# A change to a kernel

A Trainium2 kernel in Tile for eight cores. Each change is traced through the code before it is run; then its result is given, and at the end why.

## The inputs

From the reference program:

~~~python
D_MODEL = 1024
BATCH = 1
SEQ = 1024
DEPTH = 1
MIX_WIDTH = D_MODEL
HEAD_DIM = 64
N_HEADS = (MIX_WIDTH // 2) // HEAD_DIM
N_KV_HEADS = 2
ATTN_WIDTH = N_HEADS * HEAD_DIM
KV_WIDTH = N_KV_HEADS * HEAD_DIM
CONV_CH = MIX_WIDTH - ATTN_WIDTH
CONV_GROUPS = CONV_CH // HEAD_DIM
CONV_W = 31
IN_WIDTH = ATTN_WIDTH + 2 * KV_WIDTH + 2 * CONV_CH
Q_BLOCK = 128
GRID_W = 64
ROPE_THETA = 10000.0
ROPE_AXIS_DIM = HEAD_DIM // 2
N_KEYS = 128
N_EXPERTS = N_KEYS * N_KEYS
PEER_HEADS = 8
PEER_DQ = 256
PEER_TOPK = 16
TOKEN_CHUNK = 128
EPS = 1e-6
kernel_name = "hybrid_conv_gqa_peer_encoder"
_drawn_inputs = setup_float32
def setup_float32(seed: int = 0) -> dict:
    key = jax.random.key(0)
    ks = jax.random.split(key, 16)
    f32 = jnp.float32
    nrm = lambda k, shp, sc: jax.random.normal(k, shp, f32) * sc
    return {
        "x": nrm(ks[0], (BATCH, SEQ, D_MODEL), 1.0),
        "norm1_g": 1.0 + nrm(ks[1], (D_MODEL,), 0.02),
        "w_in": nrm(ks[2], (D_MODEL, IN_WIDTH), D_MODEL ** -0.5),
        "q_norm_g": 1.0 + nrm(ks[3], (HEAD_DIM,), 0.02),
        "k_norm_g": 1.0 + nrm(ks[4], (HEAD_DIM,), 0.02),
        "conv_dw": nrm(ks[5], (CONV_W, 1, CONV_CH), CONV_W ** -0.5),
        "conv_b": nrm(ks[6], (CONV_CH,), 0.01),
        "conv_ln_g": 1.0 + nrm(ks[7], (CONV_CH,), 0.02),
        "conv_ln_b": nrm(ks[8], (CONV_CH,), 0.01),
        "w_out": nrm(ks[9], (MIX_WIDTH, D_MODEL), MIX_WIDTH ** -0.5),
        "norm2_g": 1.0 + nrm(ks[10], (D_MODEL,), 0.02),
        "peer_wq": nrm(ks[11], (D_MODEL, PEER_HEADS * PEER_DQ), D_MODEL ** -0.5),
        "peer_keys": nrm(ks[12], (2, N_KEYS, PEER_DQ // 2), (PEER_DQ // 2) ** -0.5),
        "peer_u": nrm(ks[13], (N_EXPERTS, D_MODEL), D_MODEL ** -0.5),
        "peer_v": nrm(ks[14], (N_EXPERTS, D_MODEL), 0.3),
        "final_g": 1.0 + nrm(ks[15], (D_MODEL,), 0.02),
    }
def setup_float32(seed=0):
    import zlib
    import numpy as np
    out = dict(_drawn_inputs(seed))
    spreads = {}
    factors = {'norm1_g': 3.265,
     'q_norm_g': 8.0,
     'k_norm_g': 8.0,
     'conv_b': 14.269,
     'conv_ln_g': 11.79,
     'conv_ln_b': 23.676,
     'norm2_g': 9.994,
     'final_g': 8.215}
    for name, (base, spread) in spreads.items():
        noise = np.random.default_rng([zlib.crc32(name.encode()), seed]).standard_normal(out[name].shape)
        drawn = base * np.exp(spread * noise) if base else spread * noise
        out[name] = __import__('jax').numpy.asarray(drawn.astype(out[name].dtype))
    for name, factor in factors.items():
        out[name] = (out[name] * factor).astype(out[name].dtype)
    return out
def setup_inputs():
    return {k: jnp.asarray(v).astype(jnp.bfloat16) for k, v in setup_float32(0).items()}
~~~

## The kernel

This version passes the check below. Lines that stand in the diff are not repeated here, as marked.

~~~python
import math
import numpy as np
import concourse.bass as bass
from concourse import mybir
F32 = mybir.dt.float32
BF = mybir.dt.bfloat16
F16 = mybir.dt.float16
I32 = mybir.dt.int32
A = mybir.AluOpType
AF = mybir.ActivationFunctionType
AX = mybir.AxisListType
RG = [list(range(8))]
ALL = ("core_a", "core_b", "hbm")
EPS = 1e-6
PSUM = bass.MemoryType.PSUM
def input_shard_spec():
    return {
        "peer_u": (ALL, None),
        "peer_v": (ALL, None),
        "conv_dw": (None, None, ALL),
        "conv_b": (ALL,),
    }
def _rope_tables():
    t = np.arange(1024)
    inv = 10000.0 ** (-np.arange(16, dtype=np.float32) / 16)
    ar = (t // 64).astype(np.float32)[None, :] * inv[:, None]
    ac = (t % 64).astype(np.float32)[None, :] * inv[:, None]
    ang = np.concatenate([ar, ar, ac, ac], 0)
    sgn = np.concatenate([-np.ones(16), np.ones(16), -np.ones(16), np.ones(16)])[:, None]
    cos, sin = np.cos(ang), np.sin(ang) * sgn
    return (
        np.concatenate([cos, cos], 0).astype(np.float32),
        np.concatenate([sin, sin], 0).astype(np.float32),
    )
def kernel(tc, ins, outs):
    nc = tc.nc
    V, S, G, T, Y = nc.vector, nc.scalar, nc.gpsimd, nc.tensor, nc.sync
    x = ins["x"][0]
    out = outs[0][0]
    def bcast(out_ap, in_ap, pattern):
        with tc.collective(replica_groups=RG, shared_outs=[out_ap], sems=1) as cc:
            (r,) = cc.sems
            n = cc.remote_dma_broadcast_einops(out_ap, in_ap, remote_sem=r, **pattern)
            cc.wait_inc(r, n, acquire=[out_ap])
    def reduce_scatter(out_ap, in_ap, pattern):
        with tc.collective(replica_groups=RG, shared_outs=[out_ap], shared_ins=[in_ap], sems=1) as cc:
            (r,) = cc.sems
            n = cc.remote_dma_broadcast_einops(out_ap, in_ap, remote_sem=r, reduce=pattern, op=A.add)
            cc.wait_inc(r, n, acquire=[out_ap], acquire_for_writing=[in_ap])
    ypid = Y.partition_id()
    vpid = V.partition_id()
# ... lines 52 to 58 stand in the diff
        gF = pers.tile([128, 1024], BF, name="gF")
        id16 = pers.tile([128, 128], F16, name="id16")
        idb = pers.tile([128, 128], BF, name="idb")
        mhalf = pers.tile([128, 1], F32, name="mhalf")
        qT = pers.tile([128, 16, 128], F16, name="qT")
        V.memset(mhalf[:], -0.5)
        S.preload_act_table_set("natural_log_exp_and_others")
        epsc = pers.tile([128, 1], F32, name="epsc")
        V.memset(epsc[:], EPS)
        epsq = pers.tile([128, 1], F32, name="epsq")
        V.memset(epsq[:], EPS * EPS)
        with (
            tc.tile_pool(name="A", bufs=1) as ap,
            tc.tile_pool(name="Aw", bufs=2) as aw,
            tc.tile_pool(name="Aps", bufs=8, space=PSUM) as pb,
# ... lines 74 to 96 stand in the diff
            wt = ap.tile([128, 16], BF, name="wt")
# ... lines 98 to 153 stand in the diff
                V.tensor_scalar_mul(wp[:, k, 0:128], wraw[:, k, 0:128], g1[:, k:k + 1])
            wpv = wp[:, :, 0:128].rearrange("p k (b h i) -> p k b h i", h=2, i=16)
# ... lines 156 to 237 stand in the diff
                        T.matmul(ps_s[:], lhsT=qa[0:64, i * 128:(i + 1) * 128], rhs=ka[0:64, NS[m]], start=True, stop=True)
                        V.reduce_max(out=mx[:, 2 * i + m:2 * i + m + 1], in_=ps_s[:], axis=AX.X)
                mxv = mx[:].rearrange("p (i m) -> p i m", m=2)[:, 4 * n:4 * n + 4, :]
                V.tensor_tensor(mxv[:, :, 0:1], mxv[:, :, 0:1], mxv[:, :, 1:2], A.max)
                V.tensor_scalar_mul(nm[:, 4 * n:4 * n + 4].unsqueeze(2), mxv[:, :, 0:1], -1.0 / 64)
                ps_m = bank("ps_m")
# ... lines 244 to 263 stand in the diff
                    T.matmul(ps_st[:], lhsT=ka[0:65, j * 128:(j + 1) * 128], rhs=qa[0:65, NS[n]], start=True, stop=True)
                    PT = aw.tile([128, 512], BF, name="PT")
# ... lines 266 to 320 stand in the diff
                for d in range(4):
                    for k in range(8):
                        T.matmul(ps_q[:, d * 128:d * 128 + 128], lhsT=wq[:, k, (c * 4 + d) * 128:(c * 4 + d + 1) * 128],
                                 rhs=hnT[:, k, :], start=(k == 0), stop=(k == 7))
                S.copy(qT[:, 4 * c:4 * c + 4, :], ps_q[:].rearrange("p (d t) -> p d t", d=4))
            for c in range(2):
                ps_x = bank("ps_x")
                for k in range(4):
                    T.transpose(ps_x[:, k * 128:(k + 1) * 128], x1T[:, 4 * c + k, :], id32[:])
                V.tensor_copy(x1[:, c * 512:c * 512 + 512], ps_x[:])
        with (
            tc.tile_pool(name="B", bufs=1, reuse_waits="tile") as bp,
            tc.tile_pool(name="Bw", bufs=2, reuse_waits="tile") as bw,
            tc.tile_pool(name="Bps", bufs=2, space=PSUM, reuse_waits="tile") as ps_h_pool,
            tc.tile_pool(name="Bps2", bufs=2, space=PSUM, reuse_waits="tile") as ps_w_pool,
            tc.tile_pool(name="Bps3", bufs=2, space=PSUM, reuse_waits="tile") as ps_b_pool,
        ):
            Vt = bp.tile([128, 16, 1024], BF, name="Vt")
            Y.dma_start(out=Vt[:], in_=ins["peer_v"][:, :].rearrange("(i p) d -> p i d", p=128))
            Gt = bp.tile([128, 8, 16, 128], BF, name="Gt", tag="Gt")
            iot = bp.tile([128, 128], I32, name="iot")
            G.iota(iot[:], pattern=[[1, 128]], base=0, channel_multiplier=0)
            code = bp.tile([128, 54], I32, name="code")
            blocks = [(0, 1, 16, 0), (1, 1, 8, 16), (2, 2, 5, 24), (4, 4, 3, 34), (8, 8, 1, 46)]
            for a0, na, nb, o in blocks:
                G.iota(code[:, o:o + na * nb], pattern=[[16, na], [1, nb]], base=16 * a0, channel_multiplier=0)
            ioa = bp.tile([128, 16, 16], BF, name="ioa")
            G.iota(ioa[:], pattern=[[1, 16], [0, 16]], base=0, channel_multiplier=0, allow_small_or_imprecise_dtypes=True)
            ioj = bp.tile([128, 128, 16], BF, name="ioj")
            G.iota(ioj[:], pattern=[[1, 128], [0, 16]], base=0, channel_multiplier=0, allow_small_or_imprecise_dtypes=True)
            sp = bp.tile([128, 16, 128], F32, name="sp", tag="sp")
            vt = bp.tile([128, 16, 16], F32, name="vt")
            for c in range(4):
                ps_s = ps_w_pool.tile([128, 4, 128], F32, name="ps_sc", tag="w")
                for d in range(4):
                    r = c * 4 + d
                    half, h = r // 8, r % 8
                    T.matmul(ps_s[:, d, :], lhsT=qT[:, 2 * h + half, :], rhs=keysT[:, half, :], start=True, stop=True)
                V.scalar_tensor_tensor(sp[:, 4 * c:4 * c + 4, :].bitcast(I32), ps_s[:].bitcast(I32), -128,
                                       iot[:].unsqueeze(1).broadcast_to([128, 4, 128]), A.bitwise_and, A.bitwise_or)
                for d in range(4):
                    r = c * 4 + d
                    V.max(vt[:, r, 0:8], sp[:, r, :])
                    V.match_replace(sp[:, r, :], vt[:, r, 0:8], sp[:, r, :], -3e38)
                    V.max(vt[:, r, 8:16], sp[:, r, :])
            cand = bp.tile([128, 8, 54], F32, name="cand")
            for a0, na, nb, o in blocks:
                V.tensor_tensor(cand[:, :, o:o + na * nb].rearrange("p h (a b) -> p h a b", a=na),
                                vt[:, 0:8, a0:a0 + na].unsqueeze(3).broadcast_to([128, 8, na, nb]),
                                vt[:, 8:16, 0:nb].unsqueeze(2).broadcast_to([128, 8, na, nb]), A.add)
            V.scalar_tensor_tensor(cand[:].bitcast(I32), cand[:].bitcast(I32), -256,
                                   code[:].unsqueeze(1).broadcast_to([128, 8, 54]), A.bitwise_and, A.bitwise_or)
            tp = bp.tile([128, 8, 16], F32, name="tp")
            for h in range(8):
                V.max(tp[:, h, 0:8], cand[:, h, :])
                V.match_replace(cand[:, h, :], tp[:, h, 0:8], cand[:, h, :], -3e38)
                V.max(tp[:, h, 8:16], cand[:, h, :])
            ge = bp.tile([128, 8, 16], F32, name="ge")
            V.tensor_tensor(ge[:], tp[:], tp[:, :, 0:1].broadcast_to([128, 8, 16]), A.subtract)
            S.activation(out=ge[:], in_=ge[:], func=AF.Exp)
            gz = bp.tile([128, 8], F32, name="gz")
            V.reduce_sum(out=gz[:], in_=ge[:], axis=AX.X)
            V.reciprocal(gz[:], gz[:])
            pk = bp.tile([128, 3, 128], BF, name="pk")
            V.tensor_tensor(pk[:, 2, :].rearrange("p (h k) -> p h k", h=8), ge[:],
                            gz[:].unsqueeze(2).broadcast_to([128, 8, 16]), A.mult)
            ab_i = bp.tile([128, 2, 128], I32, name="ab_i")
            tpi = tp[:].bitcast(I32).rearrange("p h k -> p (h k)")
            V.tensor_scalar(ab_i[:, 0, :], tpi, 255, 4, A.bitwise_and, A.logical_shift_right)
            V.tensor_scalar(ab_i[:, 1, :], tpi, 15, None, A.bitwise_and)
            ab = bp.tile([128, 16, 16], BF, name="ab")
            V.tensor_copy(ab[:].rearrange("p (x h) k -> p x (h k)", x=2), ab_i[:])
            ix_i = bp.tile([128, 16, 16], I32, name="ix_i")
            V.tensor_scalar(ix_i[:], vt[:].bitcast(I32), 127, None, A.bitwise_and)
            ix = bp.tile([128, 16, 16], BF, name="ix")
            V.tensor_copy(ix[:], ix_i[:])
            eq = bp.tile([128, 16, 16, 16], BF, name="eq", tag="sp")
            V.tensor_tensor(eq[:], ab[:].unsqueeze(2).broadcast_to([128, 16, 16, 16]),
                            ioa[:].unsqueeze(1).broadcast_to([128, 16, 16, 16]), A.is_equal)
            V.tensor_tensor(eq[:], eq[:], ix[:].unsqueeze(3).broadcast_to([128, 16, 16, 16]), A.mult)
            V.tensor_tensor(eq[:, :, 0:8, :], eq[:, :, 0:8, :], eq[:, :, 8:16, :], A.add)
            V.tensor_tensor(eq[:, :, 0:4, :], eq[:, :, 0:4, :], eq[:, :, 4:8, :], A.add)
            V.tensor_tensor(eq[:, :, 0:2, :], eq[:, :, 0:2, :], eq[:, :, 2:4, :], A.add)
            V.tensor_tensor(pk[:, 0:2, :].rearrange("p x (h k) -> p (x h) k", h=8), eq[:, :, 0, :], eq[:, :, 1, :], A.add)
            ps_t = ps_w_pool.tile([128, 3, 128], BF, name="ps_t", tag="w")
            for c in range(3):
                T.transpose(ps_t[:, c, :], pk[:, c, :], idb[:])
            pT = bp.tile([128, 3, 128], BF, name="pT")
            V.tensor_copy(pT[:], ps_t[:])
            wr = []
            for q in range(8):
                ts = slice(q * 16, q * 16 + 16)
# ... lines 413 to 419 stand in the diff
                    ps_w = ps_w_pool.tile([128, 4, 128], F32, name="ps_w", tag="w")
                    for t in range(4):
# ... lines 422 to 432 stand in the diff
                for n in range(2):
                    ps_h = ps_h_pool.tile([128, 512], F32, name="ps_h", tag="h")
                    for k in range(8):
                        T.matmul(ps_h[:], lhsT=UT[:, k, i * 128:(i + 1) * 128], rhs=hnA[:, 4 * n:4 * n + 4, k, :],
# ... lines 437 to 442 stand in the diff
                    V.tensor_tensor(Gt[:, q, ci, :].rearrange("p i (r t) -> p i r t", r=8),
# ... lines 444 to 467 stand in the diff
~~~

## The check

Each version is built for the chip and then run in the instruction-level simulator with its race detector on. The run must end, and the outputs must be finite and agree with the reference within bounds. A version can fail by a data race, a semaphore race, a deadlock, NaN or inf, wrong values, a read of memory that it has not written, or a refusal by the build. The simulator fills memory that was never written with NaN and refuses most reads of bytes that still belong to an earlier tile. Tile gives a tile its slot at its first write; tiles of one tag take their slots in the order in which the code first writes them, while other ready work may be reordered; a deadlock over slots is found when the kernel is built. The race detector takes semaphore waits and drains, with what follows from them, as order. Queue order serves between TensorE's matmuls and transposes, except in the row-tile case below; on another engine it does not order a compute instruction's write after an earlier compute instruction's read, whatever the distance. It also counts as data races, when nothing orders them, two engines on one PSUM bank and 32-partition quadrant, reads included; two matmuls from different row tiles of one tiling mode into one bank and quadrant; and two Pool instructions in which different Q7 cores both read or both write the same 16 partitions, the cores being counted from each operand's start partition. A wait on an engine's compute instruction covers its earlier compute instructions. Most reads of SBUF or PSUM bytes last written under another tensor's name are refused, padding included.

## Change 1, to the kernel above

~~~diff
--- before.py
+++ after.py
@@ -52,7 +52,7 @@
     kvg = Y.snap(ypid // 4)
     with tc.tile_pool(name="pers", bufs=1) as pers:
         UT = pers.tile([128, 8, 2048], BF, name="UT")
-        hnA = pers.tile([128, 8, 8, 128], F16, name="hnA")
+        hnA = pers.tile([128, 8, 8, 128], F16, name="hnA", tag="hnA")
         hnT = pers.tile([128, 8, 128], F16, name="hnT")
         x1 = pers.tile([128, 1024], F32, name="x1")
         keysT = pers.tile([128, 2, 128], BF, name="keysT")
@@ -74,23 +74,8 @@
         ):
             wraw = ap.tile([128, 8, 320], BF, name="wraw")
             wv_ = ins["w_in"][:, :].rearrange("(k p) c -> p k c", p=128)
-            Y.dma_start(out=wraw[:, :, 0:64], in_=wv_[:, :, bass.ds(ypid * 64, 64)])
-            Y.dma_start(out=wraw[:, :, 64:128], in_=wv_[:, :, bass.ds(kvg * 64 + 512, 64)])
             g1b = ap.tile([128, 8], BF, name="g1b")
             S.dma_start(out=g1b[:], in_=ins["norm1_g"][:].rearrange("(k p) -> p k", p=128))
-            xT = ap.tile([128, 8, 1024], BF, name="xT")
-            for k in range(8):
-                Y.dma_start_transpose(out=xT[:, k, :], in_=x[:, k * 128:(k + 1) * 128])
-            Y.dma_start(out=wraw[:, :, 128:192], in_=wv_[:, :, bass.ds(ypid * 64 + 768, 64)])
-            Y.dma_start(out=wraw[:, :, 192:256], in_=wv_[:, :, bass.ds(ypid * 64 + 1280, 64)])
-            Y.dma_start(out=wraw[:, :, 256:320], in_=wv_[:, :, bass.ds(kvg * 64 + 640, 64)])
-            cos_np, sin_np = _rope_tables()
-            cosd = nc.inline_tensor(cos_np)
-            sind = nc.inline_tensor(sin_np)
-            cosT = ap.tile([128, 1024], F32, name="cosT", tag="cosT")
-            sinT = ap.tile([128, 1024], F32, name="sinT", tag="sinT")
-            S.dma_start(out=cosT[:], in_=cosd[:, :])
-            S.dma_start(out=sinT[:], in_=sind[:, :])
             gqk = ap.tile([128, 1], BF, name="gqk")
             S.dma_start(out=gqk[0:64, :], in_=ins["q_norm_g"][:].unsqueeze(1))
             S.dma_start(out=gqk[64:128, :], in_=ins["k_norm_g"][:].unsqueeze(1))
@@ -98,56 +83,66 @@
             V.memset(wt[:], 0.0)
             S.dma_start(out=wt[0:64, 0:16], in_=ins["conv_dw"][0:31:2, 0, :].rearrange("m c -> c m"))
             S.dma_start(out=wt[64:128, 0:15], in_=ins["conv_dw"][1:31:2, 0, :].rearrange("m c -> c m"))
+            Y.dma_start(out=wraw[:, :, 0:64], in_=wv_[:, :, bass.ds(ypid * 64, 64)])
+            Y.dma_start(out=wraw[:, :, 64:128], in_=wv_[:, :, bass.ds(kvg * 64 + 512, 64)])
+            xT = ap.tile([128, 8, 1024], BF, name="xT")
+            for k in range(8):
+                Y.dma_start_transpose(out=xT[:, k, :], in_=x[:, k * 128:(k + 1) * 128])
+            Y.dma_start(out=wraw[:, :, 128:192], in_=wv_[:, :, bass.ds(ypid * 64 + 768, 64)])
+            Y.dma_start(out=wraw[:, :, 192:256], in_=wv_[:, :, bass.ds(ypid * 64 + 1280, 64)])
+            cos_np, sin_np = _rope_tables()
+            cosd = nc.inline_tensor(cos_np)
+            sind = nc.inline_tensor(sin_np)
+            cosT = ap.tile([128, 1024], F32, name="cosT", tag="cosT")
+            sinT = ap.tile([128, 1024], F32, name="sinT", tag="sinT")
+            Y.dma_start(out=cosT[:], in_=cosd[:, :])
+            Y.dma_start(out=sinT[:], in_=sind[:, :])
+            Y.dma_start(out=wraw[:, :, 256:320], in_=wv_[:, :, bass.ds(kvg * 64 + 640, 64)])
             cb = ap.tile([128, 1], BF, name="cb")
-            S.dma_start(out=cb[64:128, :], in_=ins["conv_b"][:].unsqueeze(1))
+            Y.dma_start(out=cb[64:128, :], in_=ins["conv_b"][:].unsqueeze(1))
             lngb = ap.tile([128, 2, 8], BF, name="lngb")
-            S.dma_start(out=lngb[64:128, 0, :], in_=ins["conv_ln_g"][:].rearrange("(s p) -> p s", p=64))
-            S.dma_start(out=lngb[64:128, 1, :], in_=ins["conv_ln_b"][:].rearrange("(s p) -> p s", p=64))
+            Y.dma_start(out=lngb[64:128, 0, :], in_=ins["conv_ln_g"][:].rearrange("(s p) -> p s", p=64))
+            Y.dma_start(out=lngb[64:128, 1, :], in_=ins["conv_ln_b"][:].rearrange("(s p) -> p s", p=64))
             g2b = ap.tile([128, 8], BF, name="g2b")
-            S.dma_start(out=g2b[:], in_=ins["norm2_g"][:].rearrange("(k p) -> p k", p=128))
+            Y.dma_start(out=g2b[:], in_=ins["norm2_g"][:].rearrange("(k p) -> p k", p=128))
             for h in range(2):
                 Y.dma_start_transpose(out=keysT[:, h, :], in_=ins["peer_keys"][h])
             for k in range(8):
                 Y.dma_start_transpose(out=UT[:, k, :], in_=ins["peer_u"][:, k * 128:(k + 1) * 128])
             wo = ap.tile([128, 8, 1024], BF, name="wo")
-            S.dma_start(out=wo[0:64], in_=ins["w_out"][0:512].rearrange("(s p) d -> p s d", p=64))
-            S.dma_start(out=wo[64:128], in_=ins["w_out"][512:1024].rearrange("(s p) d -> p s d", p=64))
+            Y.dma_start(out=wo[64:128], in_=ins["w_out"][512:1024].rearrange("(s p) d -> p s d", p=64))
+            Y.dma_start(out=wo[0:64], in_=ins["w_out"][0:512].rearrange("(s p) d -> p s d", p=64))
             wq = ap.tile([128, 8, 2048], BF, name="wq")
-            S.dma_start(out=wq[:], in_=ins["peer_wq"][:, :].rearrange("(k p) c -> p k c", p=128))
-            S.dma_start(out=gF[:], in_=ins["final_g"][:].unsqueeze(0).broadcast_to([128, 1024]))
+            for c in range(4):
+                Y.dma_start(out=wq[:, :, c * 512:c * 512 + 512],
+                            in_=ins["peer_wq"][:, c * 512:c * 512 + 512].rearrange("(k p) c -> p k c", p=128))
+            Y.dma_start(out=gF[:], in_=ins["final_g"][:].unsqueeze(0).broadcast_to([128, 1024]))
             id32 = ap.tile([128, 128], F32, name="id32")
             G.memset(id32[:], 1.0)
             G.affine_select(out=id32[:], in_=id32[:], pattern=[[-1, 128]], base=0, channel_multiplier=1,
                             compare_op=A.is_equal, fill=0.0)
-            V.tensor_copy(id16[:], id32[:])
-            V.tensor_copy(idb[:], id32[:])
+            G.tensor_copy(id16[:], id32[:])
+            G.tensor_copy(idb[:], id32[:])
             onesb = ap.tile([128, 128], BF, name="onesb")
             V.memset(onesb[:], 1.0 / 1024)
-            blk = ap.tile([128, 128], F32, name="blk")
+            g1 = ap.tile([128, 8], F32, name="g1")
+            V.tensor_copy(g1[:], g1b[:])
+            blk = ap.tile([128, 128], BF, name="blk")
             V.memset(blk[:], 0.0)
             V.memset(blk[0:64, 0:64], 1.0 / 64)
             V.memset(blk[64:128, 64:128], 1.0 / 64)
             lnsel = ap.tile([128, 128], F16, name="lnsel")
-            V.memset(lnsel[:], 0.0)
-            V.memset(lnsel[64:128, :], 1.0 / 512)
+            G.memset(lnsel[:], 1.0 / 512)
             lnone = ap.tile([128, 128], BF, name="lnone")
-            V.memset(lnone[:], 1.0 / 512)
-            one1 = ap.tile([1, 1], F32, name="one1")
+            G.memset(lnone[:], 1.0 / 512)
+            one1 = ap.tile([128, 1], F32, name="one1")
             V.memset(one1[:], 1.0)
             vv = ap.tile([128, 8, 128], F16, name="vv")
-            V.memset(vv[:, :, 64:128], 1.0)
+            G.memset(vv[:, :, 64:128], 1.0)
             ka = ap.tile([128, 1024], F16, name="ka")
             V.memset(ka[64:65, :], 64.0)
             H2 = ap.tile([128, 1056], F16, name="H2")
             G.memset(H2[:], 0.0)
-            g1 = ap.tile([128, 8], F32, name="g1")
-            V.tensor_copy(g1[:], g1b[:])
-            g2 = ap.tile([128, 8], F32, name="g2")
-            V.tensor_copy(g2[:], g2b[:])
-            lng = ap.tile([128, 2, 8], F32, name="lng")
-            V.tensor_copy(lng[64:128], lngb[64:128])
-            cbf = ap.tile([128, 1], F32, name="cbf")
-            V.tensor_copy(cbf[64:128, :], cb[64:128, :])
             wp = ap.tile([128, 8, 320], F16, name="wp")
             wpp = ap.tile([128, 8, 128], F16, name="wpp")
             for k in range(8):
@@ -156,82 +151,93 @@
             wppv = wpp[:].rearrange("p k (b h i) -> p k b h i", h=2, i=16)
             for h in range(2):
                 V.tensor_copy(wppv[:, :, :, h, :], wpv[:, :, :, 1 - h, :])
-            for k in range(8):
-                V.tensor_scalar_mul(wp[:, k, 128:320], wraw[:, k, 128:320], g1[:, k:k + 1])
+            G.tensor_tensor(wp[:, :, 128:256], wraw[:, :, 128:256], g1[:].unsqueeze(2).broadcast_to([128, 8, 128]), A.mult)
+            G.tensor_tensor(wp[:, :, 256:320], wraw[:, :, 256:320], g1[:].unsqueeze(2).broadcast_to([128, 8, 64]), A.mult)
             gqf = ap.tile([128, 2], F32, name="gqf")
-            V.tensor_scalar_mul(gqf[0:64, 0:1], gqk[0:64, :], 0.125)
-            V.tensor_copy(gqf[64:128, 0:1], gqk[64:128, :])
+            G.tensor_scalar_mul(gqf[0:64, 0:1], gqk[0:64, :], 0.125)
+            G.tensor_copy(gqf[64:128, 0:1], gqk[64:128, :])
             V.stream_shuffle(gqf[:, 1:2], gqf[:, 0:1], [(i + 16) % 32 for i in range(32)])
-            V.tensor_scalar_mul(cosT[:], cosT[:], gqf[:, 0:1])
-            V.tensor_scalar_mul(sinT[:], sinT[:], gqf[:, 1:2])
+            idw = ap.tile([128, 64], F32, name="idw")
+            G.tensor_copy(idw[0:64, :], id32[0:64, 0:64])
+            G.tensor_copy(idw[64:128, :], id32[64:128, 64:128])
+            wt2 = ap.tile([128, 16], F32, name="wt2")
+            G.tensor_copy(wt2[:], wt[:])
             Wd = ap.tile([128, 16, 64], F16, name="Wd")
-            wt2 = ap.tile([128, 16], F32, name="wt2")
-            V.tensor_copy(wt2[:], wt[:])
-            for m in range(16):
-                V.tensor_scalar_mul(Wd[0:64, m, :], id32[0:64, 0:64], wt2[0:64, m:m + 1])
-                V.tensor_scalar_mul(Wd[64:128, m, :], id32[64:128, 64:128], wt2[64:128, m:m + 1])
-            lnm, rstd, qa_h = [], [], []
+            G.tensor_tensor(Wd[:], idw[:].unsqueeze(1).broadcast_to([128, 16, 64]),
+                            wt2[:].unsqueeze(2).broadcast_to([128, 16, 64]), A.mult)
+            g2 = ap.tile([128, 8], F32, name="g2")
+            G.tensor_copy(g2[:], g2b[:])
+            lng = ap.tile([128, 2, 8], F32, name="lng")
+            G.tensor_copy(lng[64:128], lngb[64:128])
+            cbf = ap.tile([128, 1], F32, name="cbf")
+            G.tensor_copy(cbf[64:128, :], cb[64:128, :])
             qa = ap.tile([128, 1024], F16, name="qa")
             mix = ap.tile([128, 1024], F16, name="mix")
             rstd = ap.tile([128, 1024], F32, name="rstd")
-            H2w = []
             sqs = []
             for k in range(8):
                 sq = ap.tile([128, 1024], BF, name=f"sq{k}", tag=f"sq{k % 4}")
-                if k % 2:
+                if k in (2, 5):
+                    V.tensor_mul(sq[:], xT[:, k, :], xT[:, k, :])
+                else:
                     S.activation(out=sq[:], in_=xT[:, k, :], func=AF.Square)
-                else:
-                    V.tensor_mul(sq[:], xT[:, k, :], xT[:, k, :])
                 sqs.append(sq)
             NS = [slice(0, 512), slice(512, 1024)]
             def bank(name):
                 return pb.tile([128, 512], F32, name=name, tag="b")
+            def proj(ps, w, n, k0=0, k1=8):
+                for k in range(k0, k1):
+                    T.matmul(ps[:], lhsT=w[k], rhs=xT[:, k, NS[n]], start=(k == 0), stop=(k == 7))
+            w_qk = [wp[:, k, 0:128] for k in range(8)]
+            w_qp = [wpp[:, k, :] for k in range(8)]
+            w_ag = [wp[:, k, 128:256] for k in range(8)]
             ps_qk = [bank(f"ps_qk{n}") for n in range(2)]
-            ps_qp = [bank(f"ps_qp{n}") for n in range(2)]
             ps_ms = [bank(f"ps_ms{n}") for n in range(2)]
             for k in range(8):
-                st = dict(start=(k == 0), stop=(k == 7))
                 for n in range(2):
-                    T.matmul(ps_qk[n][:], lhsT=wp[:, k, 0:128], rhs=xT[:, k, NS[n]], **st)
-                    T.matmul(ps_qp[n][:], lhsT=wpp[:, k, :], rhs=xT[:, k, NS[n]], **st)
-                    T.matmul(ps_ms[n][:], lhsT=onesb[:], rhs=sqs[k][:, NS[n]], **st)
+                    proj(ps_qk[n], w_qk, n, k, k + 1)
+                for n in range(2):
+                    T.matmul(ps_ms[n][:], lhsT=onesb[:], rhs=sqs[k][:, NS[n]], start=(k == 0), stop=(k == 7))
             for n in range(2):
                 ns = NS[n]
-                sqq = aw.tile([128, 512], F32, name="sqq")
+                ps_qp = bank("ps_qp")
+                proj(ps_qp, w_qp, n)
+                sqq = aw.tile([128, 512], BF, name="sqq")
                 S.activation(out=sqq[:], in_=ps_qk[n][:], func=AF.Square)
-                mse = aw.tile([128, 512], F32, name="mse")
+                mse = aw.tile([128, 512], BF, name="mse")
                 S.activation(out=mse[:], in_=ps_ms[n][:], func=AF.Identity, scale=EPS, bias=epsq[:])
                 ps_mq = bank("ps_mq")
-                T.matmul(ps_mq[:], lhsT=blk[:], rhs=sqq[:], start=True, stop=True)
-                V.tensor_add(mse[:], mse[:], ps_mq[:])
-                S.activation(out=mse[:], in_=mse[:], func=AF.Ln)
-                S.activation(out=mse[:], in_=mse[:], func=AF.Exp, scale=-0.5)
+                T.matmul(ps_mq[:], lhsT=blk[:], rhs=sqq[:], start=True, stop=False)
+                T.matmul(ps_mq[:], lhsT=idb[:], rhs=mse[:], start=False, stop=True)
+                rq = aw.tile([128, 512], F32, name="rq")
+                S.activation(out=rq[:], in_=ps_mq[:], func=AF.Ln)
+                S.activation(out=rq[:], in_=rq[:], func=AF.Exp, scale=-0.5)
                 t1 = aw.tile([128, 512], F32, name="t1")
                 t2 = aw.tile([128, 512], F32, name="t2")
-                V.tensor_mul(t1[:], ps_qk[n][:], cosT[:, ns])
-                V.tensor_mul(t2[:], ps_qp[n][:], sinT[:, ns])
+                V.scalar_tensor_tensor(t1[:], ps_qk[n][:], gqf[:, 0:1], cosT[:, ns], A.mult, A.mult)
+                V.scalar_tensor_tensor(t2[:], ps_qp[:], gqf[:, 1:2], sinT[:, ns], A.mult, A.mult)
                 V.tensor_add(t1[:], t1[:], t2[:])
-                V.tensor_mul(qa[:, ns], t1[:], mse[:])
+                V.tensor_mul(qa[:, ns], t1[:], rq[:])
                 ps_ka = bank("ps_ka")
                 T.matmul(ps_ka[0:64, :], lhsT=id16[:, 64:128], rhs=qa[:, ns], start=True, stop=True)
                 S.copy(ka[0:64, ns], ps_ka[0:64, :])
                 S.activation(out=rstd[:, ns], in_=ps_ms[n][:], func=AF.Ln, bias=epsc[:])
                 S.activation(out=rstd[:, ns], in_=rstd[:, ns], func=AF.Exp, scale=-0.5)
-            ps_v = bank("ps_v")
-            for t in range(8):
-                for k in range(8):
-                    T.matmul(ps_v[:, t * 64:t * 64 + 64], lhsT=xT[:, k, t * 128:(t + 1) * 128], rhs=wp[:, k, 256:320],
-                             start=(k == 0), stop=(k == 7))
-            ps_r = bank("ps_r")
-            for t in range(8):
-                T.matmul(ps_r[:, t:t + 1], lhsT=rstd[0:1, t * 128:(t + 1) * 128], rhs=one1[:], start=True, stop=True)
-            rcol = ap.tile([128, 8], F32, name="rcol")
-            V.tensor_copy(rcol[:], ps_r[:, 0:8])
-            V.tensor_tensor(vv[:, :, 0:64], ps_v[:].rearrange("p (t c) -> p t c", t=8),
-                            rcol[:].unsqueeze(2).broadcast_to([128, 8, 64]), A.mult)
+            for n in range(2):
+                ps_ag = bank("ps_ag")
+                proj(ps_ag, w_ag, n)
+                ag = aw.tile([128, 512], F32, name="ag")
+                V.tensor_mul(ag[:], ps_ag[:], rstd[:, NS[n]])
+                V.tensor_scalar_max(ag[64:128, :], ag[64:128, :], -40.0)
+                sg = aw.tile([64, 512], F32, name="sg")
+                S.activation(out=sg[:], in_=ag[64:128, :], func=AF.Exp, scale=-1.0)
+                S.activation(out=sg[:], in_=sg[:], func=AF.Ln, bias=one1[0:64, :])
+                S.activation(out=sg[:], in_=sg[:], func=AF.Exp, scale=-1.0)
+                V.tensor_mul(H2[0:64, 15 + n * 512:15 + n * 512 + 512], sg[:], ag[0:64, :])
+                S.copy(H2[64:128, 14 + n * 512:14 + n * 512 + 512], H2[0:64, 15 + n * 512:15 + n * 512 + 512])
             mx = ap.tile([128, 16], F32, name="mx")
             nm = ap.tile([128, 8], F16, name="nm")
-            for n in range(2):
+            def row_max(n):
                 for i in range(4 * n, 4 * n + 4):
                     for m in range(2):
                         ps_s = bank("ps_s")
@@ -244,20 +250,8 @@
                 for i in range(4):
                     T.matmul(ps_m[64:65, i * 128:(i + 1) * 128], lhsT=nm[:, 4 * n + i:4 * n + i + 1], rhs=id16[:],
                              start=True, stop=True)
-                V.tensor_copy(qa[64:65, NS[n]], ps_m[64:65, :])
-            for n in range(2):
-                ps_ag = bank("ps_ag")
-                for k in range(8):
-                    T.matmul(ps_ag[:], lhsT=wp[:, k, 128:256], rhs=xT[:, k, NS[n]], start=(k == 0), stop=(k == 7))
-                ag = aw.tile([128, 512], F32, name="ag")
-                V.tensor_mul(ag[:], ps_ag[:], rstd[:, NS[n]])
-                sg = aw.tile([64, 512], F32, name="sg")
-                S.activation(out=sg[:], in_=ag[64:128, :], func=AF.Exp, scale=-1.0)
-                V.tensor_scalar_add(sg[:], sg[:], 1.0)
-                V.reciprocal(sg[:], sg[:])
-                V.tensor_mul(H2[0:64, 15 + n * 512:15 + n * 512 + 512], sg[:], ag[0:64, :])
-            S.copy(H2[64:128, 0:1055], H2[0:64, 1:1056])
-            for n in range(2):
+                S.copy(qa[64:65, NS[n]], ps_m[64:65, :])
+            def probs(n):
                 ps_o = bank("ps_o")
                 for j in range(8):
                     ps_st = bank("ps_st")
@@ -266,55 +260,85 @@
                     S.activation(out=PT[:], in_=ps_st[:], func=AF.Exp)
                     T.matmul(ps_o[:], lhsT=vv[:, j, :], rhs=PT[:], start=(j == 0), stop=(j == 7))
                 rz = aw.tile([64, 512], F32, name="rz", tag="sg")
-                V.reciprocal(rz[:], ps_o[64:128, :])
+                S.activation(out=rz[:], in_=ps_o[64:128, :], func=AF.Ln)
+                S.activation(out=rz[:], in_=rz[:], func=AF.Exp, scale=-1.0)
                 V.tensor_mul(mix[0:64, NS[n]], ps_o[0:64, :], rz[:])
+            row_max(0)
+            ps_v = bank("ps_v")
+            for t in range(8):
+                for k in range(8):
+                    T.matmul(ps_v[:, t * 64:t * 64 + 64], lhsT=xT[:, k, t * 128:(t + 1) * 128], rhs=wp[:, k, 256:320],
+                             start=(k == 0), stop=(k == 7))
+            ps_r = bank("ps_r")
+            for t in range(8):
+                T.matmul(ps_r[:, t:t + 1], lhsT=rstd[0:1, t * 128:(t + 1) * 128], rhs=one1[0:1, :], start=True, stop=True)
+            rcol = ap.tile([128, 8], F32, name="rcol")
+            V.tensor_copy(rcol[:], ps_r[:, 0:8])
+            V.tensor_tensor(vv[:, :, 0:64], ps_v[:].rearrange("p (t c) -> p t c", t=8),
+                            rcol[:].unsqueeze(2).broadcast_to([128, 8, 64]), A.mult)
+            row_max(1)
+            mr = ap.tile([128, 8, 128], F16, name="mr")
             for n in range(2):
                 ps_c = bank("ps_c")
                 for m in range(16):
                     T.matmul(ps_c[64:128, :], lhsT=Wd[:, m, :], rhs=H2[:, n * 512 + 2 * m:n * 512 + 2 * m + 512],
                              start=(m == 0), stop=(m == 15))
-                S.activation(out=mix[64:128, NS[n]], in_=ps_c[64:128, :], func=AF.Identity, bias=cbf[64:128, :])
-            mr = ap.tile([128, 8, 128], F16, name="mr")
-            bcast(mr[:], mix[:].rearrange("p (s t) -> p s t", s=8), dict(rearrange="R p S t -> S p R t"))
+                V.tensor_scalar_add(mix[64:128, NS[n]], ps_c[64:128, :], cbf[64:128, :])
+            bcast(mr[64:128], mix[64:128, :].rearrange("p (s t) -> p s t", s=8), dict(rearrange="R p S t -> S p R t"))
+            probs(0)
+            probs(1)
+            bcast(mr[0:64], mix[0:64, :].rearrange("p (s t) -> p s t", s=8), dict(rearrange="R p S t -> S p R t"))
+            hi = slice(64, 128)
             ps_mu = bank("ps_mu")
             for s in range(8):
-                T.matmul(ps_mu[:, 0:128], lhsT=lnsel[:], rhs=mr[:, s, :], start=(s == 0), stop=(s == 7))
+                T.matmul(ps_mu[:, 0:128], lhsT=lnsel[hi, :], rhs=mr[hi, s, :], start=(s == 0), stop=(s == 7))
             xc = ap.tile([128, 8, 128], F32, name="xc", tag="cosT")
-            V.tensor_tensor(xc[64:128], mr[64:128], ps_mu[64:128, 0:128].unsqueeze(1).broadcast_to([64, 8, 128]), A.subtract)
-            sqc = ap.tile([128, 8, 128], BF, name="sqc", tag="sqc")
-            S.activation(out=sqc[64:128], in_=xc[64:128], func=AF.Square)
+            V.tensor_tensor(xc[hi], mr[hi], ps_mu[hi, 0:128].unsqueeze(1).broadcast_to([64, 8, 128]), A.subtract)
+            sqc = ap.tile([128, 8, 128], BF, name="sqc", tag="sq0")
+            G.tensor_tensor(sqc[hi], xc[hi], xc[hi], A.mult)
             ps_va = bank("ps_va")
             for s in range(8):
-                T.matmul(ps_va[:, 0:128], lhsT=lnone[64:128, :], rhs=sqc[64:128, s, :], start=(s == 0), stop=(s == 7))
+                T.matmul(ps_va[:, 0:128], lhsT=lnone[hi, :], rhs=sqc[hi, s, :], start=(s == 0), stop=(s == 7))
             va = ap.tile([128, 128], F32, name="va")
-            S.activation(out=va[64:128], in_=ps_va[64:128, 0:128], func=AF.Ln, bias=epsc[64:128])
-            S.activation(out=va[64:128], in_=va[64:128], func=AF.Exp, scale=-0.5)
-            V.tensor_tensor(xc[64:128], xc[64:128], va[64:128].unsqueeze(1).broadcast_to([64, 8, 128]), A.mult)
+            S.activation(out=va[hi], in_=ps_va[hi, 0:128], func=AF.Ln, bias=epsc[hi])
+            S.activation(out=va[hi], in_=va[hi], func=AF.Exp, scale=-0.5)
+            V.tensor_tensor(xc[hi], xc[hi], va[hi].unsqueeze(1).broadcast_to([64, 8, 128]), A.mult)
             for s in range(8):
-                V.tensor_scalar(xc[64:128, s, :], xc[64:128, s, :], lng[64:128, 0, s:s + 1], lng[64:128, 1, s:s + 1],
-                                A.mult, A.add)
-            S.activation(out=mr[64:128], in_=xc[64:128], func=AF.Silu)
+                V.tensor_scalar(xc[hi, s, :], xc[hi, s, :], lng[hi, 0, s:s + 1], lng[hi, 1, s:s + 1], A.mult, A.add)
+            sl = ap.tile([128, 8, 128], F32, name="sl", tag="sq1f")
+            V.tensor_scalar_max(sl[hi], xc[hi], -40.0)
+            S.activation(out=sl[hi], in_=sl[hi], func=AF.Exp, scale=-1.0)
+            S.activation(out=sl[hi], in_=sl[hi], func=AF.Ln, bias=one1[hi, :])
+            S.activation(out=sl[hi], in_=sl[hi], func=AF.Exp, scale=-1.0)
+            ms = ap.tile([128, 8, 128], F16, name="msilu", tag="sq2")
+            V.tensor_mul(ms[hi], sl[hi], xc[hi])
             x1T = ap.tile([128, 8, 128], F32, name="x1T", tag="sinT")
-            sq2 = ap.tile([128, 8, 128], BF, name="sq2", tag="sqc")
+            sq2 = ap.tile([128, 8, 128], BF, name="sq2", tag="sq0")
+            ps_y = [bank(f"ps_y{c}") for c in range(2)]
+            for k in range(8):
+                for s in range(8):
+                    T.matmul(ps_y[k // 4][:, (k % 4) * 128:(k % 4) * 128 + 128], lhsT=wo[hi, s, k * 128:(k + 1) * 128],
+                             rhs=ms[hi, s, :], start=(s == 0 and k % 4 == 0), stop=False)
+            xg = ap.tile([128, 8, 128], F32, name="xg", tag="cosT")
             for c in range(2):
-                ps_y = bank("ps_y")
-                for kk in range(4):
-                    k = c * 4 + kk
+                for k in range(4 * c, 4 * c + 4):
                     for s in range(8):
-                        T.matmul(ps_y[:, kk * 128:kk * 128 + 128], lhsT=wo[:, s, k * 128:(k + 1) * 128], rhs=mr[:, s, :],
-                                 start=(s == 0), stop=(s == 7))
+                        T.matmul(ps_y[c][:, (k % 4) * 128:(k % 4) * 128 + 128], lhsT=wo[0:64, s, k * 128:(k + 1) * 128],
+                                 rhs=mr[0:64, s, :], start=False, stop=(s == 7 and k % 4 == 3))
                 cs = slice(4 * c, 4 * c + 4)
-                V.tensor_tensor(x1T[:, cs], ps_y[:].rearrange("p (k t) -> p k t", k=4),
+                V.tensor_tensor(x1T[:, cs], ps_y[c][:].rearrange("p (k t) -> p k t", k=4),
                                 xT[:, cs, bass.ds(vpid * 128, 128)], A.add)
                 S.activation(out=sq2[:, cs], in_=x1T[:, cs], func=AF.Square)
+                V.tensor_tensor(xg[:, cs], x1T[:, cs], g2[:, cs].unsqueeze(2).broadcast_to([128, 4, 128]), A.mult)
             ps_m2 = bank("ps_m2")
             for k in range(8):
                 T.matmul(ps_m2[:, 0:128], lhsT=onesb[:], rhs=sq2[:, k, :], start=(k == 0), stop=(k == 7))
             r2 = ap.tile([128, 128], F32, name="r2")
-            S.activation(out=r2[:], in_=ps_m2[:, 0:128], func=AF.Sqrt, bias=epsc[:])
-            V.reciprocal(r2[:], r2[:])
-            for k in range(8):
-                V.scalar_tensor_tensor(hnT[:, k, :], x1T[:, k, :], g2[:, k:k + 1], r2[:], A.mult, A.mult)
+            S.activation(out=r2[:], in_=ps_m2[:, 0:128], func=AF.Ln, bias=epsc[:])
+            S.activation(out=r2[:], in_=r2[:], func=AF.Exp, scale=-0.5)
+            for c in range(2):
+                cs = slice(4 * c, 4 * c + 4)
+                V.tensor_tensor(hnT[:, cs], xg[:, cs], r2[:].unsqueeze(1).broadcast_to([128, 4, 128]), A.mult)
             bcast(hnA[:], hnT[:], dict(repeat="R p k t -> S p R k t"))
             for c in range(4):
                 ps_q = bank("ps_q")
@@ -413,7 +437,8 @@
                 oa = bw.tile([128, 128, 16], BF, name="oa")
                 ob = bw.tile([128, 128, 16], BF, name="ob")
                 V.tensor_tensor(oa[:], ioj[:], pT[:, 0, ts].unsqueeze(1).broadcast_to([128, 128, 16]), A.is_equal)
-                G.tensor_tensor(oa[:], oa[:], pT[:, 2, ts].unsqueeze(1).broadcast_to([128, 128, 16]), A.mult)
+                G.tensor_tensor(oa[:, 0:64], oa[:, 0:64], pT[:, 2, ts].unsqueeze(1).broadcast_to([128, 64, 16]), A.mult)
+                V.tensor_tensor(oa[:, 64:128], oa[:, 64:128], pT[:, 2, ts].unsqueeze(1).broadcast_to([128, 64, 16]), A.mult)
                 V.tensor_tensor(ob[:], ioj[:], pT[:, 1, ts].unsqueeze(1).broadcast_to([128, 128, 16]), A.is_equal)
                 wS = bw.tile([128, 128, 16], BF, name="wS", tag="wS")
                 for b in range(4):
@@ -422,11 +447,8 @@
                         tt = b * 4 + t
                         T.matmul(ps_w[:, t, :], lhsT=ob[:, :, tt], rhs=oa[:, :, tt], start=True, stop=True)
                     src = ps_w[:].rearrange("p t i -> p i t")
-                    if b % 4 == 3:
-                        V.tensor_copy(wS[:, :, b * 4:b * 4 + 4], src)
-                    else:
-                        S.copy(wS[:, :, b * 4:b * 4 + 4], src)
-                wr_q = bp.tile([128, 8, 256], BF, name=f"wr{q}")
+                    S.copy(wS[:, :, b * 4:b * 4 + 4], src)
+                wr_q = bp.tile([128, 8, 256], BF, name=f"wr{q}", tag=f"wr{q}")
                 bcast(wr_q[:], wS[:].rearrange("p (s i) t -> p s (i t)", s=8), dict(rearrange="R p S t -> S p R t"))
                 wr.append(wr_q)
             for i in range(16):
@@ -437,6 +459,7 @@
                                  start=(k == 0), stop=(k == 7))
                     S.activation(out=Gt[:, :, i, n * 64:n * 64 + 64].rearrange("p q (r t) -> p r q t", r=4),
                                  in_=ps_h[:].rearrange("p (r q t) -> p r q t", r=4, q=8), func=AF.Gelu_apprx_tanh)
+            ss = bp.tile([128, 1], F32, name="ss")
             for q in range(8):
                 for c in range(4):
                     ci = slice(c * 4, c * 4 + 4)
@@ -444,24 +467,31 @@
                                     Gt[:, q, ci, :].rearrange("p i (r t) -> p i r t", r=8),
                                     wr[q][:].rearrange("p r (i t) -> p i r t", i=16)[:, ci], A.mult)
                 ps_o = ps_b_pool.tile([128, 1024], F32, name="ps_out", tag="o")
-                for i in range(16):
-                    for n in range(2):
-                        T.matmul(ps_o[:, n * 512:n * 512 + 512], lhsT=Gt[:, q, i, :],
-                                 rhs=Vt[:, i, n * 512:n * 512 + 512], start=(i == 0), stop=(i == 15))
                 part = bw.tile([128, 1024], BF, name="part", tag="wS")
-                S.copy(part[:, 0:512], ps_o[:, 0:512])
-                V.tensor_copy(part[:, 512:1024], ps_o[:, 512:1024])
-                if q == 0:
-                    rd = bp.tile([128, 1024], BF, name="rd")
-                reduce_scatter(rd[q * 16:q * 16 + 16, :], part[:], "R (S t) n -> S t n")
-            V.tensor_add(x1[:], x1[:], rd[:])
-            ss = bp.tile([128, 1], F32, name="ss")
-            junk = bp.tile([128, 1024], BF, name="junk", tag="sp")
-            S.activation(out=junk[:], in_=x1[:], func=AF.Square, accum_out=ss[:])
-            S.activation(out=ss[:], in_=ss[:], func=AF.Sqrt, scale=1.0 / 1024, bias=epsc[:])
-            V.reciprocal(ss[:], ss[:])
-            ob_ = bp.tile([128, 1024], BF, name="ofin")
-            V.scalar_tensor_tensor(ob_[:], x1[:], ss[:], gF[:], A.mult, A.mult)
-            og = bp.tile([128, 8, 1024], BF, name="og", tag="Gt")
-            bcast(og[:], ob_[:], dict(repeat="R p d -> S p R d"))
-            Y.dma_start(out=out.rearrange("(r p) d -> p r d", p=128), in_=og[:])
+                g = q // 2
+                if q % 2 == 0:
+                    rd = bp.tile([32, 1024], BF, name=f"rd{g}", tag=f"wr{q}")
+                rows = slice(q % 2 * 16, q % 2 * 16 + 16)
+                for n in range(2):
+                    cs = slice(n * 512, n * 512 + 512)
+                    for i in range(16):
+                        T.matmul(ps_o[:, cs], lhsT=Gt[:, q, i, :], rhs=Vt[:, i, cs], start=(i == 0), stop=(i == 15))
+                    S.copy(part[:, n * 512:n * 512 + 256], ps_o[:, n * 512:n * 512 + 256])
+                    V.tensor_copy(part[:, n * 512 + 256:n * 512 + 512], ps_o[:, n * 512 + 256:n * 512 + 512])
+                    if q == 7:
+                        reduce_scatter(rd[rows, cs], part[:, cs], "R (S t) n -> S t n")
+                if q < 7:
+                    reduce_scatter(rd[rows, :], part[:], "R (S t) n -> S t n")
+                if q % 2 == 0:
+                    continue
+                gr = slice(32 * g, 32 * g + 32)
+                V.tensor_add(x1[gr], x1[gr], rd[:])
+                junk = bp.tile([128, 1024], BF, name="junk", tag="sp")
+                S.activation(out=junk[gr], in_=x1[gr], func=AF.Square, accum_out=ss[gr])
+                S.activation(out=ss[gr], in_=ss[gr], func=AF.Ln, scale=1.0 / 1024, bias=epsc[gr])
+                S.activation(out=ss[gr], in_=ss[gr], func=AF.Exp, scale=-0.5)
+                fin = bp.tile([128, 1024], BF, name="fin")
+                V.scalar_tensor_tensor(fin[gr], x1[gr], ss[gr], gF[gr], A.mult, A.mult)
+                og = pers.tile([128, 8, 1024], BF, name="og", tag="hnA")
+                bcast(og[gr], fin[gr], dict(repeat="R p d -> S p R d"))
+                Y.dma_start(out=out.rearrange("(r g p) d -> g p r d", p=32, g=4)[g], in_=og[gr])
~~~

### Trace

1. Hunks in order.
   - hnA gains `tag="hnA"`.
   - Loads move between the sync and scalar queues. wq is loaded in four parts.
   - Setup copies move to the Pool engine. blk becomes BF, and one1 becomes [128,1].
   - wp columns 128 to 320, column 0 of gqf, idw, wt2, Wd, g2, lng and cbf are built on Pool.
   - The projection is reordered. ps_mq becomes a two-matmul group, and rq is new.
   - The gate uses Exp/Ln/Exp, and H2's shifted half is copied per n.
   - row_max and probs become functions. The mix broadcast is split into partitions 64:128 and 0:64.
   - The layer norm is limited to `hi`, with new tiles sl, ms and xg. ps_y is two banks, filled first from rows 64:128 and then from rows 0:64.
   - r2 uses Ln/Exp. The oa multiply is split between Pool and Vector.
   - wr gets tags. rd becomes [32,1024] on tag wr{q}. The final norm runs per 32 rows, and og takes tag hnA.

2. Loads. xT, wraw, cosT and wq are each still written in full by DMAs to their own tiles. wq's parts c = 0..3 cover columns 0 to 2048. cosT and sinT are no longer scaled in place; gqf enters through `V.scalar_tensor_tensor(t1[:], ps_qk[n][:], gqf[:, 0:1], cosT[:, ns], ...)`. That has one PSUM tensor, one SBUF tensor and one pointer scalar, which is legal.

3. Pool setup. Does any Pool instruction start at a partition other than 0? `G.tensor_copy(gqf[64:128, 0:1], gqk[64:128, :])`, `G.tensor_copy(idw[64:128, :], id32[64:128, 64:128])`, `G.tensor_copy(lng[64:128], lngb[64:128])`, the cbf copy and the sqc multiply all do. The check counts Q7 cores from an operand's start partition, so core 0 there serves partitions 64 to 79. In a full 128-partition instruction core 4 serves them.

4. Pool neighbours of the gqf copy. As written, the code places `G.tensor_tensor(wp[:, :, 256:320], ...)` before it, over 128 partitions: core 4 reads and writes partitions 64 to 79. `G.tensor_scalar_mul(gqf[0:64, 0:1], ...)` follows on partitions 0 to 63, and then the copy has core 0 read and write partitions 64 to 79. Does a wait separate the two? The copy needs gqk, which comes from a scalar-queue DMA; it needs nothing from wp. Tile emits waits only for overlapping accesses, and gqf and wp are different bytes. The Trainium skill's GPSIMD reference says consecutive Pool instructions are no barrier: a core starts the next instruction when its own share is done. So two cores touch the same 16 partitions with no order between them.

5. The same question for idw. `G.tensor_copy(idb[:], id32[:])` reads id32 partitions 64 to 79 through core 4; `G.tensor_copy(idw[64:128, :], ...)` reads them through core 0. Two reads create no dependency. Then `G.tensor_copy(wt2[:], wt[:])`, whose core 4 writes partitions 64 to 79, follows the idw copy, whose core 0 writes them, and wt2 does not depend on idw. Reordering of ready work may change the neighbours, but each half-partition Pool copy stands among full-width ones that do not depend on it. The removed passing code had the gqf, lng and cbf copies on Vector and no idw copy, and its printed Pool instructions start at partition 0. This is a data race under the check's stated rule.

6. ps_mq: the blk matmul starts the group and the idb matmul adds. Both have K = 128, one row tile. idb is written by Pool before them. Legal.

7. H2 shift. n=0 writes columns 14..525 from 15..526; n=1 writes 526..1037 from 527..1038. The last conv trip reads 512+30 up to 1054, and the rest holds the memset 0. Column 526 of the lower half is still 0 only if read at n=0; that copy's last source is 526, which n=0's multiply (15..526) wrote. Closed by `H2[0:64, 15 + n * 512:...]`.

8. mr is written by two broadcasts, on 64:128 and 0:64. ps_mu and xc read only `hi`, and the low half is read after the second broadcast. No unwritten byte is read.

9. ps_y. First loop: `T.matmul(ps_y[k // 4]..., lhsT=wo[hi, s, ...], rhs=ms[hi, s, :], start=(s == 0 and k % 4 == 0), stop=False)`, contracting partitions 64..127. k=0,s=0 clears the bank's bits; at k=1,s=0 columns 128..255 have clear bits and are overwritten, then added to. The values are right. Second loop: lhsT `wo[0:64, ...]`, start=False, into the same ps_y[c], all 128 output partitions. These are row tiles at 64 and at 0 of one 64-row mode.

10. Is anything ordering the second loop after the first? Its inputs are wo, loaded early, and mr[0:64], from a broadcast finished independently of the first loop. `xg` and the x1T addition come later and are not inputs. For c=0, k=0 the low matmul follows 32 high matmuls into ps_y[1], but distance in the queue is no wait. Tile gives two TensorE instructions queue order only, which does not hold across row tiles of one tiling mode in one bank and quadrant. The PSUM page of the Trainium skill quotes that different row tiles may not access one bank at the same time and that software must synchronise them. No wait is printed between them. In the removed code each matmul used `wo[:, s, ...]` with K = 128, a single row tile. Second data race, on PSUM.

11. Other places. The accumulation into `x1[gr]` with rd at partitions 0..31 gives two SBUF inputs in different quadrants for g = 1, 2, 3. Tile inserts waits for the hang case; the Trainium skill's VectorE page says the vendor's back end refuses such a tensor_tensor. Whether the check's build applies that test is not shown by the kernel, so it remains a second way to fail.

12. rd takes tag wr{q} for q = 0,2,4,6: wr[q] was last read by the Gt multiply earlier in that trip, and 2048 bytes fit 4096. Rows 0..15 and 16..31 are both reduced before the add. og reuses hnA's 16384 bytes after the last ps_h matmul, and each og waits for the previous store. No cycle appears.

13. Forecast. Numerics and slots look sound. The Pool half-partition copies come first and have no wait between them and independent full-width instructions; the ps_y halves from row tiles 64 and 0 are unordered on every schedule. Both are data races. The quadrant mismatch in the final add is a lesser chance of refusal at build.

Verdict before the run: it fails with a data race (chance of passing: 5 in 100).

### Result

The version failed with a data race.

~~~text
concourse.bass_interp.WorkerRaceCondition: Worker process crashed during simulation: 2 (exit code 1), 3 (exit code 1), 5 (exit code 1), 6 (exit code 1), 7 (exit code 1)
Worker 2 raised bass_rust.PsumBankConflict: PSUM bank conflict (core 1): PE WRITE(ps_y0_711) and the earlier PE WRITE(ps_y0_711) both use PSUM bank 6, partitions 0-31, and nothing orders them: the earlier instruction is PE instruction #548 and engine PE is only synchronized with PE instructions through #484. PSUM collision: two Tensor Engine matmuls from different row tiles (stationary operands at SBUF partitions 64 and 0, tiling mode 64x128) write the same PSUM bank quadrant (partitions 0-127 and 0-127) without ordering. The PE array runs different row tiles of one tiling mode concurrently; o [cut]
Prior Instruction I-744 :  PE Matmult out=[dt.float32@ps_y0_711_set+384:[[512, 128], [1, 128]]] in=[dt.float16@msilu_707_set+66432:[[1024, 64], [1, 128]], dt.bfloat16@wo_173_set+531840:[[8192, 64], [1, 128]]] start_tensor_calc=False stop_tensor_calc=False tile_size=(64, 128) tile_position=(64, 0) ldweights=False  layer=timed_kernel
Current Instruction I-778 :  PE Matmult wait:S[DMAHOSTGEN3_88]>=16 out=[dt.float32@ps_y0_711_set:[[512, 128], [1, 128]]] in=[dt.float16@mr_532_set:[[1024, 64], [1, 128]], dt.bfloat16@wo_173_set:[[8192, 64], [1, 128]]] start_tensor_calc=False stop_tensor_calc=False tile_size=(64, 128) tile_position=(0, 0) ldweights=False  layer=timed_kernel
Prior Instruction Traceback:
File "kernel.py", line 320, in kernel
T.matmul(ps_y[k // 4][:, (k % 4) * 128:(k % 4) * 128 + 128], lhsT=wo[hi, s, k * 128:(k + 1) * 128],
~~~

## Trying a fix

Step 10 found this fault. I-744 is the high loop's k = 3, s = 7 matmul into `ps_y0`, from row tile 64; I-778 is the low loop's k = 0, s = 0 matmul, from row tile 0. PE is synchronised only through #484, not #548. The message is cut.

~~~diff
--- before.py
+++ after.py
@@ -315,18 +315,22 @@
             x1T = ap.tile([128, 8, 128], F32, name="x1T", tag="sinT")
             sq2 = ap.tile([128, 8, 128], BF, name="sq2", tag="sq0")
-            ps_y = [bank(f"ps_y{c}") for c in range(2)]
+            ps_z = [bank(f"ps_z{c}") for c in range(2)]
             for k in range(8):
                 for s in range(8):
-                    T.matmul(ps_y[k // 4][:, (k % 4) * 128:(k % 4) * 128 + 128], lhsT=wo[hi, s, k * 128:(k + 1) * 128],
-                             rhs=ms[hi, s, :], start=(s == 0 and k % 4 == 0), stop=False)
+                    T.matmul(ps_z[k // 4][:, (k % 4) * 128:(k % 4) * 128 + 128], lhsT=wo[hi, s, k * 128:(k + 1) * 128],
+                             rhs=ms[hi, s, :], start=(s == 0), stop=(s == 7))
+            for c in range(2):
+                cs = slice(4 * c, 4 * c + 4)
+                V.tensor_tensor(x1T[:, cs], ps_z[c][:].rearrange("p (k t) -> p k t", k=4),
+                                xT[:, cs, bass.ds(vpid * 128, 128)], A.add)
             xg = ap.tile([128, 8, 128], F32, name="xg", tag="cosT")
             for c in range(2):
+                ps_y = bank("ps_y")
                 for k in range(4 * c, 4 * c + 4):
                     for s in range(8):
-                        T.matmul(ps_y[c][:, (k % 4) * 128:(k % 4) * 128 + 128], lhsT=wo[0:64, s, k * 128:(k + 1) * 128],
-                                 rhs=mr[0:64, s, :], start=False, stop=(s == 7 and k % 4 == 3))
+                        T.matmul(ps_y[:, (k % 4) * 128:(k % 4) * 128 + 128], lhsT=wo[0:64, s, k * 128:(k + 1) * 128],
+                                 rhs=mr[0:64, s, :], start=(s == 0), stop=(s == 7))
                 cs = slice(4 * c, 4 * c + 4)
-                V.tensor_tensor(x1T[:, cs], ps_y[c][:].rearrange("p (k t) -> p k t", k=4),
-                                xT[:, cs, bass.ds(vpid * 128, 128)], A.add)
+                V.tensor_tensor(x1T[:, cs], ps_y[:].rearrange("p (k t) -> p k t", k=4), x1T[:, cs], A.add)
                 S.activation(out=sq2[:, cs], in_=x1T[:, cs], func=AF.Square)
                 V.tensor_tensor(xg[:, cs], x1T[:, cs], g2[:, cs].unsqueeze(2).broadcast_to([128, 4, 128]), A.mult)
~~~

Each row tile now has its own two banks, and Vector joins the halves in `x1T` with one PSUM input per add. Four tiles of tag `b` fit among eight slots, and a reused bank waits for its reader. SBUF use does not grow. The half-partition Pool instructions remain: the run passed the setup ones without a report, but an iota near the `sqc` multiply, or the untested tail with `rd` and `og`, may still show a hidden fault. Chance of passing: 66 in 100.

The patched version passed the check.

The pass confirms that separate banks for the two row tiles end the collision; the patched version was not run on a chip. It cures the fault, since no PSUM tile now takes matmuls from both halves. It gives up the single accumulation: two more Vector adds join the halves through `x1T`. The per-k `start=(s == 0)` was not tested alone. The feared faults near `sqc` and in the tail did not show.

## Why change 1 failed

The rule is in the check: queue order does not serve across row tiles of one tiling mode that write one bank and quadrant. The Trainium skill's PSUM page makes software order them. Before the change `wo[:, s, ...]` was one 128-row tile. That page measured error 1004 for overlapping row tiles; here 32 matmuls into `ps_y1` lie between the pair and matmuls complete in program order, so whether they overlap on a chip is unclear.

The trace in hindsight. The forecast of a data race was right. Step 10 decided it, naming the exact loops.

Step 13 ranks wrongly: "The Pool half-partition copies come first". The only printed report is the PE pair, and "Both are data races" is false of the Pool copies.

The conclusions of steps 4 and 5 are false for this kernel, although their counting of cores and the hazard itself are right. "This is a data race under the check's stated rule" fails because the patched version keeps every one of those Pool lines and passed. "Tile emits waits only for overlapping accesses" was a guess about the builder; what orders those copies is not printed.

Step 11's doubt is settled for this check: the patched version keeps `V.tensor_add(x1[gr], x1[gr], rd[:])`, and it was built and passed. The VectorE page says the vendor's back end refuses such an instruction; the check's build did not refuse this one.

The doubts of steps 7, 8 and 12 stay closed, as those lines pass unchanged. Step 9's argument about a single `start` per bank was not confirmed by a pass, because the patched version gives each k its own `start=(s == 0)`.

To carry over. When a full-height contraction is split into two partition halves, check whether both halves write one PSUM bank and 32-partition quadrant. Different row tiles of one tiling mode need separate banks, separate quadrants, or a wait or an explicit drain between them, because queue order does not count between them.
